# A change to a kernel

A Trainium2 kernel in Tile for eight cores. Each change is traced through the code before it is run; then its result is given, and at the end why.

## The inputs

From the reference program:

~~~python
D_MODEL = 1024
BATCH = 1
SEQ = 512
DEPTH = 2
GRID_W = 64
CTX_LEN = 256
MIX_W = D_MODEL
N_MIXERS = 4
GROUP_W = MIX_W // N_MIXERS
HEAD_DIM = 64
A_HEADS = GROUP_W // HEAD_DIM
A_KV_HEADS = A_HEADS // 2
A_WINDOW = 128
A_BLOCK = 128
B_CHUNK = 128
B_GROUPS = 4
B_GROUP_W = GROUP_W // B_GROUPS
C_POOLS = (2, 4, 8, 16)
C_GROUP_W = GROUP_W // len(C_POOLS)
D_HEADS = GROUP_W // HEAD_DIM
D_WIN_ROWS = 8
D_WIN_COLS = 16
FF_DIM = ((8 * D_MODEL + 3 * 256 - 1) // (3 * 256)) * 256
ROPE_BASE = 10000.0
NORM_EPS = 1e-6
NEG_INF = -1e30
IN_WIDTHS = (A_HEADS * HEAD_DIM, A_KV_HEADS * HEAD_DIM, A_KV_HEADS * HEAD_DIM,
             GROUP_W, GROUP_W,
             GROUP_W,
             D_HEADS * HEAD_DIM, D_HEADS * HEAD_DIM, D_HEADS * HEAD_DIM)
IN_TOTAL = sum(IN_WIDTHS)
kernel_name = "hymba_style_hybrid_dit_block"
_drawn_inputs = setup_float32
def setup_float32(seed: int = 0) -> dict:
    key = jax.random.key(0)
    ks = jax.random.split(key, 24)
    f32 = jnp.float32
    def nrm(k, shape, s):
        return jax.random.normal(k, shape, f32) * s
    D, L = D_MODEL, DEPTH
    return {
        "x": nrm(ks[0], (BATCH, SEQ, D), 1.0),
        "c": nrm(ks[1], (BATCH, D), 1.0),
        "ctx": nrm(ks[2], (BATCH, CTX_LEN, D), 1.0),
        "c_ctx": nrm(ks[3], (D,), 1.0),
        "w_mod": nrm(ks[4], (L, D, 6 * D), 0.5 * D ** -0.5),
        "b_mod": nrm(ks[5], (L, 6 * D), 0.02),
        "g_mix": 1.0 + nrm(ks[6], (L, D), 0.05),
        "g_ffn": 1.0 + nrm(ks[7], (L, D), 0.05),
        "w_in": nrm(ks[8], (L, D, IN_TOTAL), D ** -0.5),
        "w_out": nrm(ks[9], (L, MIX_W, D), MIX_W ** -0.5),
        "a_q_gain": 1.0 + nrm(ks[10], (L, HEAD_DIM), 0.05),
        "a_k_gain": 1.0 + nrm(ks[11], (L, HEAD_DIM), 0.05),
        "a_sink": nrm(ks[12], (L, A_HEADS), 0.5),
        "b_v_gain": 1.0 + nrm(ks[13], (L, GROUP_W), 0.05),
        "b_w_s": nrm(ks[14], (L, B_GROUPS, B_CHUNK, B_CHUNK), B_CHUNK ** -0.5),
        "b_b_s": 1.0 + nrm(ks[15], (L, B_GROUPS, B_CHUNK), 0.02),
        "c_w_pool": nrm(ks[16], (L, len(C_POOLS), C_GROUP_W, C_GROUP_W), C_GROUP_W ** -0.5),
        "c_scale": 1.0 + nrm(ks[17], (L, GROUP_W), 0.1),
        "d_q_gain": 1.0 + nrm(ks[18], (L, HEAD_DIM), 0.05),
        "d_k_gain": 1.0 + nrm(ks[19], (L, HEAD_DIM), 0.05),
        "d_rpb": nrm(ks[20], (L, D_HEADS, 2 * D_WIN_ROWS - 1, 2 * D_WIN_COLS - 1), 0.1),
        "w_gate": nrm(ks[21], (L, D, FF_DIM), D ** -0.5),
        "w_up": nrm(ks[22], (L, D, FF_DIM), D ** -0.5),
        "w_down": nrm(ks[23], (L, FF_DIM, D), FF_DIM ** -0.5),
    }
def setup_float32(seed=0):
    import zlib
    import numpy as np
    out = dict(_drawn_inputs(seed))
    spreads = {}
    factors = {'ctx': 2.943,
     'g_mix': 3.296,
     'g_ffn': 2.693,
     'a_q_gain': 8.0,
     'a_k_gain': 8.0,
     'a_sink': 8.0,
     'b_v_gain': 7.296,
     'b_b_s': 8.0,
     'c_scale': 3.061,
     'd_q_gain': 8.0,
     'd_k_gain': 8.0,
     'd_rpb': 39.765}
    for name, (base, spread) in spreads.items():
        noise = np.random.default_rng([zlib.crc32(name.encode()), seed]).standard_normal(out[name].shape)
        drawn = base * np.exp(spread * noise) if base else spread * noise
        out[name] = __import__('jax').numpy.asarray(drawn.astype(out[name].dtype))
    for name, factor in factors.items():
        out[name] = (out[name] * factor).astype(out[name].dtype)
    return out
def setup_inputs():
    return {k: jnp.asarray(v).astype(jnp.bfloat16) for k, v in setup_float32(0).items()}
~~~

## The kernel

This version passes the check below. Parts that the changes do not touch are left out, as marked.

~~~python
import numpy as np
import concourse.bass as bass
from concourse import mybir
BF = mybir.dt.bfloat16
F32 = mybir.dt.float32
AF = mybir.ActivationFunctionType
OP = mybir.AluOpType
AXL = mybir.AxisListType
AX = ("core_a", "core_b", "hbm")
GRP = [list(range(8))]
NEG = -1e30
def input_shard_spec():
    return {
        "x": (None, AX, None),
        "ctx": (None, AX, None),
        "c": (None, AX),
        "c_ctx": (AX,),
        "w_mod": (None, AX, None),
        "w_gate": (None, None, AX),
        "w_up": (None, None, AX),
        "w_down": (None, AX, None),
    }
def _bf(a):
    import ml_dtypes
    return np.ascontiguousarray(a.astype(ml_dtypes.bfloat16))
# ... lines 26 to 54 left out
    add = np.zeros((2, 128, 896))
    add[0] = np.where(np.abs(j[None, :] - 384 - p[:, None]) <= 128, 0.0, NEG)
    cq = p % 64
    ck = j % 64
    st = np.clip(cq - 8, 0, 48)
    ok = (ck[None, :] >= st[:, None]) & (ck[None, :] < st[:, None] + 16)
    mul[1] = ok
    add[1] = np.where(ok, 0.0, NEG)
# ... lines 63 to 75 left out
    pc = np.zeros((8, 128, 8), np.float32)
# ... lines 77 to 85 left out
def kernel(tc, ins, outs):
    nc = tc.nc
    T = {k: nc.inline_tensor(v, name="tab_" + k) for k, v in _tables().items()}
    from contextlib import ExitStack
    with ExitStack() as es:
        W = es.enter_context(tc.sbuf_pool(name="W", bufs=1))
        A = es.enter_context(tc.sbuf_pool(name="A", bufs=1))
        A2 = es.enter_context(tc.sbuf_pool(name="A2", bufs=2))
        PB = es.enter_context(tc.psum_pool(name="PB", bufs=2))
        PP = es.enter_context(tc.psum_pool(name="PP", bufs=2))
        PC = es.enter_context(tc.psum_pool(name="PC", bufs=2))
        dram = es.enter_context(tc.tile_pool(name="dram", bufs=1, space=bass.MemoryType.DRAM))
        def big():
            return PB.tile([128, 1024], F32, name="S")
        def sp(dt=F32):
            return PP.tile([128, 512 if dt == F32 else 1024], dt, name="pt")
        def sc(dt=F32):
            return PC.tile([128, 512 if dt == F32 else 1024], dt, name="bc")
        def exch(pairs, mode, stream=None, after=()):
            with ExitStack() as st:
                for t in after:
                    st.enter_context(tc.issue_after(t.ins))
                with tc.collective(replica_groups=GRP, shared_outs=[o for o, _, _ in pairs], sems=len(pairs), stream=stream) as cc:
                    for i, (o, s, pat) in enumerate(pairs):
                        inc = cc.remote_dma_broadcast_einops(o, s, remote_sem=cc.sems[i], sizes={"j": 4} if "(j p)" in pat else None, **{mode: pat})
                    for i, (o, s, pat) in enumerate(pairs):
                        cc.wait_inc(cc.sems[i], inc, acquire=[o])
                    return cc.last_trigger
        SYNC = mybir.DependencyInfo(mybir.DependencyClass.Sync, mybir.DependencyReason.DATA)
        gate = [None]
        def ld(out, in_, eng=None):
            d = (eng or nc.sync).dma_start(out=out, in_=in_)
            if gate[0] is not None:
                tc.add_manual_dep(d.ins, gate[0].ins.name, SYNC, reason="bulk load behind the exchange")
            return d
        pidS = nc.sync.partition_id()
# ... lines 122 to 124 left out
        c2 = W.tile([128, 2], BF, name="c2")
        nc.sync.dma_start(out=c2[:, 0:1], in_=ins["c"].rearrange("o d -> d o"))
        nc.scalar.dma_start(out=c2[:, 1:2], in_=ins["c_ctx"][:].rearrange("(d o) -> d o", o=1))
        wm0 = W.tile([128, 6144], BF, name="wm0", tag="wm")
        nc.sync.dma_start(out=wm0[:, 0:2048], in_=ins["w_mod"][0, :, 0:2048])
        cst = W.tile([128, 896], BF, name="cst")
        ident, ones, oblk, flip, rot = [cst[:, i * 128:(i + 1) * 128] for i in range(5)]
        sel = cst[0:4, 640:896].rearrange("p (a b) -> p a b", a=2)
        xsh = W.tile([96, 1024], BF, name="xsh")
        nc.scalar.dma_start(out=xsh[0:64, :], in_=ins["x"][0])
        nc.scalar.dma_start(out=cst[:, 0:256], in_=T["cst"][:, 0:256])
        nc.scalar.dma_start(out=xsh[64:96, :], in_=ins["ctx"][0])
        vecr = W.tile([128, 128], BF, name="vecr")
        cs2 = W.tile([128, 2, 512], F32, name="cs2")
        cosT, sinT = cs2[:, 0, :], cs2[:, 1, :]
        pct = W.tile([128, 8], F32, name="pct")
        band = W.tile([128, 4, 96], BF, name="band")
        msk = W.tile([128, 2, 896], BF, name="msk")
        mulT, addT = msk[:, 0, :], msk[:, 1, :]
        vec2r = W.tile([16, 128], BF, name="vec2r")
        wqkv = [W.tile([128, 8, 192], BF, name=f"wqkv{l}") for l in range(2)]
        wbc = {}
        wo = {}
        wg = [W.tile([128, 8, 352], BF, name=f"wg{l}") for l in range(2)]
        wu = [W.tile([128, 8, 352], BF, name=f"wu{l}") for l in range(2)]
        wd = [W.tile([128, 3, 1024], BF, name=f"wd{l}") for l in range(2)]
        wpool = [W.tile([128, 2, 128], BF, name=f"wpool{l}") for l in range(2)]
        wsr = [W.tile([96, 4, 128], BF, name=f"wsr{l}") for l in range(2)]
        bsr = [W.tile([4, 96], BF, name=f"bsr{l}") for l in range(2)]
        rp = W.tile([15, 2, 128], BF, name="rp")
        scr = dram.tile([2 * 16 * 128], BF, name="scr")
        rT = [W.tile([128, 896], BF, name=f"rT{l}") for l in range(2)]
        skr = W.tile([128, 2, 4], BF, name="skr")
        qoff = pidS * 64 + typ * 1024
        koff = typ * (pidS * 64 + 1280) + (1 - typ) * ((pidS // 2) * 64 + 256)
        voff = typ * (pidS * 64 + 1536) + (1 - typ) * ((pidS // 2) * 64 + 384)
        qoff, koff, voff = [nc.sync.snap(nc.s_assert_within(v, 0, 1984)) for v in (qoff, koff, voff)]
        def load_qkv(l):
            wi = ins["w_in"][l].rearrange("(k p) f -> p k f", p=128)
            ld(wqkv[l][:, :, 0:64], wi[:, :, bass.ds(qoff, 64)])
            ld(wqkv[l][:, :, 64:128], wi[:, :, bass.ds(koff, 64)])
            if l:
                load_v(l)
        def load_v(l):
            ld(wqkv[l][:, :, 128:192], ins["w_in"][l].rearrange("(k p) f -> p k f", p=128)[:, :, bass.ds(voff, 64)])
        def load_uv(l):
            wbc[l] = W.tile([128, 8, 768], BF, name=f"wbc{l}", tag="wbc")
            for h in (1, 0):
                ld(wbc[l][:, :, 256 * h:256 * h + 256], ins["w_in"][l].rearrange("(k p) f -> p k f", p=128)[:, :, 512 + 256 * h:768 + 256 * h])
        def load_c(l):
            ld(wbc[l][:, :, 512:768], ins["w_in"][l].rearrange("(k p) f -> p k f", p=128)[:, :, 1024:1280])
        def load_rpb():
            nc.vector.memset(rp[:], 0.0)
            nc.gpsimd.dma_start(out=rp[:, :, 48:79], in_=ins["d_rpb"][:, bass.ds(pidG % 4, 1)].rearrange("l h a b -> (h a) l b"))
        def load_rT(l, eng):
            for r2 in range(2):
                o = l * 2048 + (1 - r2) * 128
                src = scr[o:o + 1]
                src = bass.AP(tensor=src.tensor, offset=src.offset, ap=[[1, 64], [128, 14], [1, 64]])
                ld(rT[l][r2 * 64:(r2 + 1) * 64, :].rearrange("p (m c) -> p m c", c=64), src, eng)
        def load_small(l):
            ws = ins["b_w_s"][l]
            ld(wsr[l][0:64], ws[:, bass.ds((pidS % 2) * 64, 64), :].rearrange("g p q -> p g q"))
            ld(wsr[l][64:96], ws[:, bass.ds((pidS % 4) * 32, 32), :].rearrange("g p q -> p g q"))
            ld(bsr[l][:, 0:64], ins["b_b_s"][l][:, bass.ds((pidS % 2) * 64, 64)])
            ld(bsr[l][:, 64:96], ins["b_b_s"][l][:, bass.ds((pidS % 4) * 32, 32)])
            nc.gpsimd.memset(wpool[l][:], 0.0)
            for g2 in range(2):
                ld(wpool[l][g2 * 64:(g2 + 1) * 64, :, g2 * 64:(g2 + 1) * 64],
                   ins["c_w_pool"][l].rearrange("(a b) c d -> b c a d", b=2)[g2])
        def load_out(l):
            wo[l] = W.tile([128, 8, 1024], BF, name=f"wo{l}", tag="wo")
            w = ins["w_out"][l]
            ld(wo[l][:, 4:8, :], w[256:768, :].rearrange("(k p) n -> p k n", p=128))
            for half, base in ((0, 0), (1, 768)):
                v = w[base:base + 256, :].rearrange("(R j p) n -> j R p n", R=4, j=4)
                for j in range(4):
                    ld(wo[l][half * 64:(half + 1) * 64, j, :], v[j])
        def load_gu(l):
            ld(wg[l][:], ins["w_gate"][l].rearrange("(k p) f -> p k f", p=128))
            ld(wu[l][:], ins["w_up"][l].rearrange("(k p) f -> p k f", p=128))
        def load_dn(l):
            ld(wd[l][:, 0:2, :], ins["w_down"][l][0:256].rearrange("(k p) f -> p k f", p=128))
            ld(wd[l][0:96, 2, :], ins["w_down"][l][256:352])
        nc.vector.memset(vec2r[:], 0.0)
        load_rpb()
        csr = A.tile([128, 2, 72], F32, name="csr", tag="gx")
        ld(csr[:].rearrange("p a b -> p (a b)"), T["cs"][bass.ds(typ, 1)].rearrange("o p f -> (o p) f"))
        ld(vecr[0:96, :], ins["b_mod"].rearrange("l (k p) -> (l k) p", p=128))
        ld(vecr[96:112, :], ins["g_mix"].rearrange("l (k p) -> (l k) p", p=128))
        ld(vecr[112:128, :], ins["g_ffn"].rearrange("l (k p) -> (l k) p", p=128))
        ld(vec2r[10:12, 0:64], ins["a_q_gain"][:, :])
        ld(vec2r[10:12, 64:128], ins["a_k_gain"][:, :])
        ld(vec2r[12:14, 0:64], ins["d_q_gain"][:, :])
        ld(vec2r[12:14, 64:128], ins["d_k_gain"][:, :])
        ld(vec2r[2:6, :], ins["c_scale"].rearrange("l (k p) -> (l k) p", p=128))
        ld(vec2r[6:10, :], ins["b_v_gain"].rearrange("l (k p) -> (l k) p", p=128))
        ld(cst[:, 256:896], T["cst"][:, 256:896])
        ld(pct[:], T["pc"][bass.ds(pidS, 1)].rearrange("o p f -> (o p) f"))
        sk_ap = ins["a_sink"][:, :]
        ld(skr[:], bass.AP(tensor=sk_ap.tensor, offset=sk_ap.offset, ap=[[0, 128], [4, 2], [1, 4]]))
        ENG = mybir.EngineType
        es.enter_context(tc.manual_schedule(engines={ENG.PE, ENG.Activation, ENG.DVE, ENG.SP}))
        qk = {}
        for tag, Tn in (("x", 512), ("c", 256)):
            qk[tag] = [W.tile([128, Tn], BF, name=f"{a}T{tag}") for a in "qk"]
            for t in qk[tag]:
                nc.vector.memset(t[64:128], 0.0)
        one1 = W.tile([128, 64], BF, name="one1")
        nc.vector.memset(one1[:], 1.0)
        epst = W.tile([128, 1], F32, name="epst")
        nc.vector.memset(epst[:], 1e-6)
        act = nc.scalar.activation
        V = nc.vector
        mm = nc.tensor.matmul
        def lnexp():
            return nc.scalar.preload_act_table_set("natural_log_exp_and_others")
        EPS = 1e-6
        GC = float(np.sqrt(2.0 / np.pi))
        HS = [slice(0, 4), slice(4, 8)]
        last = [None]
        def send(pairs, mode, stream=None):
            last[0] = exch(pairs, mode, stream, after=[last[0]] if last[0] is not None else ())
            return last[0]
        mod = [W.tile([128, 6, 8, 2], F32, name=f"mod{l}") for l in range(2)]
        def modulation(l, wm, s0, s1):
            return mod_send(l, mod_mm(wm, s0, s1), s0, s1)
        def mod_mm(wm, s0, s1):
            n = (s1 - s0) * 8
            ps = sp()
            for i in range(n):
                m = s0 * 8 + i
                mm(ps[:, 2 * i:2 * i + 2], wm[:, m * 128:(m + 1) * 128], cs[:], start=True, stop=True)
            return ps
        def mod_send(l, ps, s0, s1):
            n = (s1 - s0) * 8
            mp = A.tile([128, 2 * n], F32, name=f"mp{l}{s0}", tag="mp")
            V.tensor_copy(mp[:], ps[:, 0:2 * n])
            mg = A.tile([128, 8, 2 * n], F32, name=f"mg{l}{s0}", tag="mg")
            return mg, send([(mg[:], mp[:], "R p f -> S p R f")], "repeat", stream="m")
        def mod_finish(l, mg, s0, s1):
            n = (s1 - s0) * 8
            md = mod[l][:, s0:s1].rearrange("p s k v -> p (s k v)")
            V.tensor_reduce(md, mg[:].rearrange("p r f -> p f r"), AXL.X, OP.add)
            mv = mod[l][:, s0:s1].rearrange("p s k v -> p (s k) v")
            b = vec[:, l * 48 + s0 * 8:l * 48 + s1 * 8].unsqueeze(2).to_broadcast([128, n, 2])
            V.tensor_add(mv, mv, b)
            for s, gb in ((1, 96), (4, 112)):
                if s0 <= s < s1:
                    v = mod[l][:, s]
                    g = vec[:, gb + l * 8:gb + l * 8 + 8].unsqueeze(2).to_broadcast([128, 8, 2])
                    V.scalar_tensor_tensor(v, v, 1.0, g, OP.add, OP.mult)
        def bc(l, s, v, n, h):
            return mod[l][:, s, 4 * h:4 * h + 4, v].unsqueeze(2).to_broadcast([128, 4, n])
        class Norm:
            def __init__(self, l, xt, n, s_sh, s_sc, tag, pads=False, early=False):
                self.l, self.xt, self.n, self.s_sh, self.s_sc, self.tag, self.pads, self.early = l, xt, n, s_sh, s_sc, tag, pads, early
                self.v = 0 if n == 64 else 1
                self.a = A.tile([128, 8, n], F32, name=f"na{self.v}")
                self.sq = A.tile([128, 8, n], BF, name=f"sq{self.v}")
                self.r = A2.tile([128, n], F32, name=f"r{self.v}")
                self.hT = A.tile([128, 8, n], BF, name=f"hT{tag}")
            def half(self, h):
                ks = HS[h]
                act(self.sq[:, ks], self.xt[:, ks], AF.Square)
                if not self.early:
                    e = nc.gpsimd if self.v == 0 else nc.vector
                    e.tensor_tensor(self.a[:, ks], self.xt[:, ks], bc(self.l, self.s_sc, self.v, self.n, h), OP.mult)
            def sums(self):
                ps = sp()
                for k in range(8):
                    mm(ps[:, 0:self.n], ones, self.sq[:, k, :], start=k == 0, stop=k == 7)
                act(self.r[:], ps[:, 0:self.n], AF.Ln, bias=epst[:])
                act(self.r[:], self.r[:], AF.Exp, scale=-0.5)
            def rb(self):
                return self.r[:].unsqueeze(1).to_broadcast([128, 4, self.n])
            def pre(self):
                for h, ks in enumerate(HS):
                    e = nc.gpsimd if self.v == 0 and h else V
                    e.tensor_tensor(self.a[:, ks], self.xt[:, ks], self.rb(), OP.mult)
            def fin(self):
                n, v = self.n, self.v
                H = [A.tile([128, 4, 16 + 8 * n], BF, name=f"H{self.tag}{h}") for h in range(2)]
                prs = []
                for h, ks in enumerate(HS):
                    in1 = bc(self.l, self.s_sc, v, n, h) if self.early else self.rb()
                    V.tensor_tensor(self.a[:, ks], self.a[:, ks], in1, OP.mult)
                    V.tensor_tensor(self.hT[:, ks], self.a[:, ks], bc(self.l, self.s_sh, v, n, h), OP.add)
                    if self.pads:
                        nc.gpsimd.memset(H[h][:, :, 0:8], 0.0)
                        nc.gpsimd.memset(H[h][:, :, 8 + 8 * n:16 + 8 * n], 0.0)
                    prs.append((H[h][:, :, 8:8 + 8 * n], self.hT[:, ks, :], "R p k t -> S p k (R t)"))
                tr = send(prs, "repeat", stream="c" if v else None)
                return self.hT, H, tr
        vec2 = W.tile([128, 16], F32, name="vec2")
        def prep_gain(l, d):
            gq = W.tile([128, 1], F32, name=f"gq{l}")
            g2 = W.tile([128, 1], F32, name=f"g2{l}")
            V.tensor_mul(gq[:], vec2[:, 10 + l:11 + l], pct[:, 5:6])
            V.tensor_mul(g2[:], vec2[:, 12 + l:13 + l], pct[:, 6:7])
            V.tensor_add(gq[:], gq[:], g2[:])
            V.tensor_scalar_mul(gq[0:64], gq[0:64], 0.125)
            rg = W.tile([128, 128], BF, name=f"rg{l}")
            V.tensor_scalar_mul(rg[:], rot, gq[:])
            d.update(gq=gq, rg=rg)
        def prep_bias(l, d):
            TT = W.tile([128, 896], BF, name=f"TT{l}")
            e = V if l else nc.gpsimd
            e.tensor_tensor(TT[:], rT[l][:], mulT, OP.mult)
            if l:
                V.tensor_tensor(TT[:], TT[:], addT, OP.add)
            d.update(TT=TT)
        def prep_sink(l, d):
            skf = W.tile([128, 1], F32, name=f"skf{l}")
            sk = W.tile([128, 1], BF, name=f"sk{l}")
            t4 = W.tile([128, 4], F32, name=f"t4{l}")
            V.tensor_tensor(t4[:], skr[:, l, :], pct[:, 0:4], OP.mult)
            V.tensor_reduce(skf[:], t4[:], AXL.X, OP.add)
            V.tensor_add(sk[:], skf[:], pct[:, 4:5])
            d.update(sk=sk)
        def prep_bc(l, d):
            wsT = W.tile([128, 4, 96], BF, name=f"wsT{l}")
            tp = PB.tile([128, 2048], BF, name="S")
            for g in range(4):
                nc.tensor.transpose(tp[:, g * 96:(g + 1) * 96], wsr[l][:, g, :], ident[0:96, 0:96])
            nc.scalar.copy(wsT[:].rearrange("p g t -> p (g t)"), tp[:, 0:384])
            bsb = W.tile([128, 2, 96], F32, name=f"bsb{l}")
            ps = big()
            for gp in range(2):
                mm(ps[:, gp * 96:(gp + 1) * 96], sel[:, gp, :], bsr[l][:], start=True, stop=True)
            nc.scalar.copy(bsb[:].rearrange("p g t -> p (g t)"), ps[:, 0:192])
            d.update(wsT=wsT, bsb=bsb)
        class QK:
            def __init__(self, l, H, n, pr, tag):
                self.l, self.H, self.n, self.pr = l, H, n, pr
                self.ss = {}
                Tn = 8 * n
                self.ps = [big(), big()] if n == 64 else [sp()]
                self.sq = A.tile([128, Tn], BF, name=f"qsq{n}")
                self.sd = A.tile([128, Tn], F32, name=f"qsd{n}")
                self.q, self.k = qk[tag]
                if n == 64:
                    self.qn = A.tile([128, Tn], BF, name="qn")
                    self.t1 = A.tile([128, Tn], F32, name="t1")
            def p(self, i):
                return self.ps[i][:, 0:256]
            def proj(self, i, ks=range(8)):
                for k in ks:
                    mm(self.p(i), wqkv[self.l][:, k, 0:128], self.H[k // 4][:, k % 4, 8 + 256 * i:264 + 256 * i], start=k == 0, stop=k == 7)
            def square(self, i):
                c = slice(256 * i, 256 * i + 256)
                act(self.sq[:, c], self.p(i), AF.Square)
                if self.n == 64:
                    nc.scalar.copy(self.qn[:, c], self.p(i))
                    V.scalar_tensor_tensor(self.t1[:, c], self.p(i), self.pr["gq"][:], cosT[:, c], OP.mult, OP.mult)
            def sums(self, i):
                c = slice(256 * i, 256 * i + 256)
                ss = self.ss[i] = sp() if self.n == 64 else self.ps[i]
                mm(ss[:, 256:512], oblk, self.sq[:, c], start=True, stop=True)
                if self.n == 64:
                    mm(ss[:, 0:256], self.pr["rg"][:], self.qn[:, c], start=True, stop=True)
                act(self.sd[:, c], ss[:, 256:512], AF.Ln, bias=epst[:])
                act(self.sd[:, c], self.sd[:, c], AF.Exp, scale=-0.5)
            def rope(self, i):
                c = slice(256 * i, 256 * i + 256)
                t2 = A2.tile([128, 256], F32, name="t2")
                V.tensor_tensor(t2[:], self.ss[i][:, 0:256], sinT[:, c], OP.mult)
                V.tensor_tensor(self.t1[:, c], self.t1[:, c], t2[:], OP.add)
            def fin(self, i):
                c = slice(256 * i, 256 * i + 256)
                if self.n == 64:
                    V.tensor_tensor(self.k[0:64, c], self.t1[64:128, c], self.sd[64:128, c], OP.mult)
                    (nc.gpsimd if self.l else V).tensor_tensor(self.q[0:64, c], self.t1[0:64, c], self.sd[0:64, c], OP.mult)
                else:
                    gq = self.pr["gq"]
                    V.scalar_tensor_tensor(self.k[0:64, c], self.p(i)[64:128], gq[64:128], self.sd[64:128, c], OP.mult, OP.mult)
            def finq(self):
                V.scalar_tensor_tensor(self.q[0:64, :], self.p(0)[0:64], self.pr["gq"][0:64], self.sd[0:64, :], OP.mult, OP.mult)
        def v_proj(l, H, n, tag, late=False, v=None):
            nt = 8 * n // 128
            ps = sc()
            for t in range(nt):
                for k in range(8):
                    mm(ps[:, t * 64:(t + 1) * 64], H[k // 4][:, k % 4, 8 + 128 * t:136 + 128 * t],
                       wqkv[l][:, k, 128:192], start=k == 0, stop=k == 7)
            if not late:
                v = A.tile([128, nt, 64], BF, name=f"v{tag}")
            return v, lambda: V.tensor_copy(v[:].rearrange("p a b -> p (a b)"), ps[:, 0:nt * 64])
        class Att:
            def __init__(self, pr, q, kts, vts, TT, asrc, n):
                self.pr, self.q, self.kts, self.vts, self.TT, self.asrc, self.n = pr, q, kts, vts, TT, asrc, n
                self.nk = sum(w for _, w in kts)
                self.S_, self.st, self.P, self.pt, self.PT, self.D, self.rb, self.O = {}, {}, {}, {}, {}, {}, {}, {}
            def S(self, i, js=None):
                if i not in self.S_:
                    self.S_[i] = big() if self.n == 64 else sc()
                S = self.S_[i]
                o = 0
                for j, (kT, w) in enumerate(self.kts):
                    if js is None or j in js:
                        hasb = self.TT is not None and j == 0
                        if hasb:
                            b0 = 384 - 128 * i
                            mm(S[:, o:o + w], flip, self.TT[:, b0:b0 + w], start=True, stop=False)
                        mm(S[:, o:o + w], self.q[:, i * 128:(i + 1) * 128], kT[:, 0:w], start=not hasb, stop=True)
                    o += w
                if js is None or len(self.kts) - 1 in js:
                    mm(S[:, o:o + 1], ident, self.pr["sk"][:], start=True, stop=True)
            def mx(self, i):
                st = self.st[i] = A.tile([128, 4], F32, name=f"st{i}")
                V.tensor_reduce(st[:, 0:1], self.S_[i][:, 0:self.nk + 1], AXL.X, OP.max, negate=True)
            def ex(self, i):
                st, nk = self.st[i], self.nk
                P = self.P[i] = A2.tile([128, nk + 1], BF, name=f"P{self.n}")
                act(P[:], self.S_[i][:, 0:nk + 1], AF.Exp, bias=st[:, 0:1], accum_out=st[:, 1:2])
            def T(self, i):
                nkt = self.nk // 128
                pt = self.pt[i] = sp(BF) if self.n == 64 else PB.tile([128, 2048], BF, name="S")
                P = self.P[i]
                for kt in range(nkt):
                    nc.tensor.transpose(pt[:, kt * 128:(kt + 1) * 128], P[:, kt * 128:(kt + 1) * 128], ident)
                self.PT[i] = [A2.tile([128, nkt // 2, 128], BF, name=f"PT{self.n}{h}") for h in range(2)]
            def cp(self, i, h):
                if h >= 2:
                    pv = self.pt[i][:, 0:self.nk].rearrange("p (a b) -> p a b", b=128)
                    for g in range(2):
                        (V.tensor_copy if h == 2 else nc.scalar.copy)(self.PT[i][g][:], pv[:, 3 * g:3 * g + 3])
                    return
                nkt = self.nk // 128
                hs = slice(0, nkt // 2) if h == 0 else slice(nkt // 2, nkt)
                pv = self.pt[i][:, 0:self.nk].rearrange("p (a b) -> p a b", b=128)
                (nc.scalar.copy if h else V.tensor_copy)(self.PT[i][h][:], pv[:, hs])
            def dv(self, *js):
                for i in js:
                    V.reciprocal(self.st[i][:, 2:3], self.st[i][:, 1:2])
                for i in js:
                    D = self.D[i] = A2.tile([128, 128], BF, name="D")
                    V.tensor_scalar_mul(D[:], ident, self.st[i][:, 2:3])
            def pv(self, i, late=False):
                O = self.O[i] = sc() if self.n == 64 else big()
                for kt, (v, vi) in enumerate(self.vts):
                    mm(O[0:64, 0:128], v[:, vi, :], self.PT[i][2 * kt // len(self.vts)][:, kt % (len(self.vts) // 2), :], start=kt == 0, stop=kt == len(self.vts) - 1)
                mm(O[0:64, 128:256], one1[:], self.D[i][:], start=True, stop=True)
                if not late:
                    self.den(i)
            def den(self, i):
                O = self.O[i]
                rb = self.rb[i] = A2.tile([64, 128], F32, name="rb")
                (V.tensor_copy if self.n == 64 and i < 1 else nc.scalar.copy)(rb[:], O[0:64, 128:256])
            def out(self, i):
                nd = 128 // self.n
                V.tensor_tensor(self.asrc[:, i * nd:(i + 1) * nd, :], self.O[i][0:64, 0:128].rearrange("p (s t) -> p s t", s=nd),
                                self.rb[i][:].rearrange("p (s t) -> p s t", s=nd), OP.mult)
            def send(self, tag):
                att = A.tile([128, 4, self.n], BF, name=f"att{tag}", tag=f"att{self.n}")
                tr = send([(att[:], self.asrc[:], "R (j p) S t -> S (R p) j t")], "rearrange", stream="c" if self.n == 32 else None)
                return att, tr
        class Mix:
            def __init__(self, l, pr, hT, H, n):
                self.l, self.pr, self.hT, self.H, self.n = l, pr, hT, H, n
                self.o = 0 if n == 64 else 64
                self.gx = A.tile([128, 256 + 2 * n], F32, name=f"gx{n}", tag="gx")
                self.g = A.tile([128, 256 + 2 * n], F32, name=f"gv{n}", tag=f"gv{n}")
            def uv(self):
                l, n, H = self.l, self.n, self.H
                dv = 2 if n == 64 else 4
                ps = self.ps = sc()
                for k in range(8):
                    mm(ps[:, 0:256], H[k // 4][:, k % 4, bass.ds((pidT // dv) * 128 + 8, 128)], wbc[l][:, k, 256:512], start=k == 0, stop=k == 7)
                if n == 32:
                    self.u()
            def u(self):
                l, n, ps = self.l, self.n, self.ps
                for m in range(2):
                    for k in range(8):
                        mm(ps[:, 256 + m * n:256 + m * n + n], wbc[l][:, k, m * 128:(m + 1) * 128], self.hT[:, k, :], start=k == 0, stop=k == 7)
            def raw(self):
                ps = self.ps[:, 0:256 + 2 * self.n]
                nc.scalar.copy(self.gx[:], ps)
                act(self.g[:], ps, AF.Square)
            def p1(self, e):
                e.tensor_scalar(self.g[:], self.g[:], -2 * 0.044715 * GC, -2 * GC, OP.mult, OP.add)
                e.tensor_tensor(self.g[:], self.g[:], self.gx[:], OP.mult)
            def p1b(self):
                V.tensor_scalar_min(self.g[:], self.g[:], 43.0)
            def sig(self, i):
                if i == 1:
                    act(self.g[:], self.g[:], AF.Ln, bias=1.0)
                else:
                    act(self.g[:], self.g[:], AF.Exp, scale=1.0 if i == 0 else -1.0)
            def p2(self, e):
                for c in (slice(0, 256), slice(256, 256 + 2 * self.n)):
                    e.tensor_tensor(self.g[:, c], self.g[:, c], self.gx[:, c], OP.mult)
            def c(self):
                w = self.n + 16
                cps = sp() if self.n == 64 else big()
                for k in range(8):
                    mm(cps[0:w, 0:256], self.H[k // 4][:, k % 4, bass.ds(pidT * self.n, w)], wbc[self.l][:, k, 512:768], start=k == 0, stop=k == 7)
                self.cin = A.tile([w, 256], BF, name=f"cin{w - 16}")
                nc.scalar.copy(self.cin[:], cps[0:w, 0:256])
            def ln1(self):
                bs = A.tile([128, 6], F32, name=f"bst{self.n}")
                V.bn_stats(bs[:], self.g[:, 0:256])
                mv = A.tile([128, 4], F32, name=f"bmv{self.n}")
                V.bn_aggr(mv[:, 0:2], bs[:])
                self.mv = mv
            def ln2(self):
                mv = self.mv
                act(mv[:, 2:3], mv[:, 1:2], AF.Ln, bias=epst[:])
                act(mv[:, 3:4], mv[:, 2:3], AF.Exp, scale=-0.5)
            def vhat(self):
                mv = self.mv
                vh = self.vh = A.tile([128, 256], BF, name=f"vh{self.n}")
                V.tensor_scalar(vh[:], self.g[:, 0:256], mv[:, 0:1], mv[:, 3:4], OP.subtract, OP.mult)
            def pool(self):
                n, o = self.n, self.o
                pps = big()
                for g in range(4):
                    mm(pps[(g % 2) * 64:(g % 2) * 64 + 64, (g // 2) * n:(g // 2) * n + n],
                       self.cin[:, g * 64:(g + 1) * 64], band[0:n + 16, g, o:o + n], start=True, stop=True)
                pT = self.pT = A.tile([128, 2, n], BF, name=f"pT{n}")
                nc.scalar.copy(pT[:].rearrange("p a b -> p (a b)"), pps[:, 0:2 * n])
            def zp(self):
                l, n = self.l, self.n
                ops_ = (sc() if n == 64 else big())[:, 0:2 * n]
                for gp in range(2):
                    mm(ops_[:, gp * n:gp * n + n], wpool[l][:, gp, :], self.pT[:, gp, :], start=True, stop=True)
                mb = self.mb = A.tile([128, 4, n], BF, name=f"mb{n}")
                for gp in range(2):
                    act(mb[:, 2 + gp, :], ops_[:, gp * n:gp * n + n], AF.Copy, scale=vec2[:, 2 + 2 * l + gp:3 + 2 * l + gp])
            def z(self):
                l, n, o = self.l, self.n, self.o
                zv = (sp() if n == 64 else big())[:, 0:2 * n].rearrange("p (m t) -> p m t", m=2)
                for g in range(4):
                    mm(zv[(g % 2) * 64:(g % 2) * 64 + 64, g // 2, :], self.vh[:, g * 64:(g + 1) * 64],
                       self.pr["wsT"][:, g, o:o + n], start=True, stop=True)
                mb = self.mb
                zt = A.tile([128, 2, n], F32, name=f"zt{n}", tag="gx")
                for gp in range(2):
                    V.scalar_tensor_tensor(zt[:, gp, :], zv[:, gp, :], vec2[:, 6 + 2 * l + gp:7 + 2 * l + gp],
                                           self.pr["bsb"][:, gp, o:o + n], OP.mult, OP.add)
                V.tensor_tensor(mb[:, 0:2, :], zt[:], self.g[:, 256:256 + 2 * n].rearrange("p (m t) -> p m t", m=2), OP.mult)
        class Out:
            def __init__(self, l, mb, xt, n, tag):
                self.l, self.mb, self.xt, self.n = l, mb, xt, n
                self.v = 0 if n == 64 else 1
                self.x1 = A.tile([128, 8, n], F32, name=f"x1{tag}", tag=f"x1{n}")
                self.ps = [big()[:, 0:4 * n].rearrange("p (d t) -> p d t", d=4) for _ in range(2)]
            def mbpart(self, kks):
                for h in range(2):
                    for d in range(4):
                        dt = 4 * h + d
                        for kk in kks:
                            mm(self.ps[h][:, d], wo[self.l][:, kk, dt * 128:(dt + 1) * 128], self.mb[:, kk - 4, :],
                               start=kk == 6 and d == 0, stop=False, skip_group_check=True)
            def attpart(self, att, h):
                for d in range(4):
                    dt = 4 * h + d
                    for kk in range(4):
                        mm(self.ps[h][:, d], wo[self.l][:, kk, dt * 128:(dt + 1) * 128], att[:, kk, :], start=False, stop=kk == 3, skip_group_check=True)
                ks = HS[h]
                V.tensor_tensor(self.x1[:, ks], self.ps[h], bc(self.l, 2, self.v, self.n, h), OP.mult)
                V.tensor_tensor(self.x1[:, ks], self.x1[:, ks], self.xt[:, ks], OP.add)
        class FFN:
            def __init__(self, l, H, n, xt, chunks=None):
                self.l, self.H, self.n, self.xt = l, H, n, xt
                self.v = 0 if n == 64 else 1
                self.Tn = 8 * n
                self.av = A.tile([128, 3, self.Tn], BF, name=f"act{n}")
                self.x2 = A.tile([128, 8, n], F32, name="x2x" if n == 64 else "x2c")
                self.chunks = chunks or [[0, 1, 2, 3], [4, 5, 6, 7]]
                self.dst = []
                self.ps = {}
                self.t = {}
            def up(self, f, w):
                M = 128 if f < 2 else 96
                if self.n == 64:
                    p = self.ps[f, w] = sc() if w else sp()
                elif w:
                    p = self.ps[f, 1] = self.pair[:, 256:512]
                else:
                    self.pair = sc()
                    p = self.ps[f, 0] = self.pair[:, 0:256]
                wt = (wg, wu)[w][self.l]
                for k in range(8):
                    mm(p[0:M, 0:self.Tn], wt[:, k, f * 128:f * 128 + M], self.H[k // 4][:, k % 4, 8:8 + self.Tn], start=k == 0, stop=k == 7)
            def up2(self, f):
                p = [sp(), sc()]
                for h in range(2):
                    for w in range(2):
                        self.ps[f, w] = p[w]
                        for k in range(4 * h, 4 * h + 4):
                            mm(p[w][:, 0:self.Tn], (wg, wu)[w][self.l][:, k, f * 128:(f + 1) * 128], self.H[h][:, k % 4, 8:8 + self.Tn], start=k == 0, stop=k == 7)
            def silu(self, f):
                M = 128 if f < 2 else 96
                t = self.t[f] = A2.tile([128, self.Tn], BF, name=f"sg{self.n}")
                act(t[0:M], self.ps[f, 0][0:M, 0:self.Tn], AF.Silu)
            def gate(self, f):
                M = 128 if f < 2 else 96
                V.tensor_tensor(self.av[0:M, f, :], self.ps[f, 1][0:M, 0:self.Tn], self.t[f][0:M], OP.mult)
            def down(self, c, d):
                ch = self.chunks[c]
                if d == 0:
                    self.src = A.tile([128, 8, len(ch), self.n], BF, name=f"ds{self.n}{c}", tag=f"ds{self.n}{c}" if c < 2 else f"ds32{c - 2}")
                dt = ch[d]
                ps = sp() if d % 2 else sc()
                for f in range(3):
                    M = 128 if f < 2 else 96
                    mm(ps[:, 0:self.Tn], wd[self.l][0:M, f, dt * 128:(dt + 1) * 128], self.av[0:M, f, :], start=f == 0, stop=f == 2)
                (nc.scalar.copy if d % 2 else V.tensor_copy)(self.src[:, :, d, :], ps[:, 0:self.Tn].rearrange("p (s t) -> p s t", s=8))
            def a2a(self, c):
                dst = A.tile([128, 8, len(self.chunks[c]), self.n], BF, name=f"dd{self.n}{c}", tag=f"dd{self.n}{c}" if c < 2 else f"dd32{c - 2}")
                self.dst.append(dst)
                return send([(dst[:], self.src[:], "R p S d t -> S p R d t")], "rearrange",
                            stream="c" if self.n == 32 else (None, "b", "d", "e")[c])
            def reduce(self, c, dst=None):
                ch = self.chunks[c]
                n, x2, dc = self.n, self.x2, len(ch)
                ps = big()
                for r in range(8):
                    mm(ps[:, 0:dc * n], ident, self.dst[c][:, r].rearrange("p d t -> p (d t)"), start=r == 0, stop=r == 7)
                for o in range(0, dc, 4):
                    ks = slice(ch[o], ch[o] + min(4, dc))
                    m = ks.stop - ks.start
                    g = mod[self.l][:, 5, ks, self.v].unsqueeze(2).to_broadcast([128, m, n])
                    V.tensor_tensor(x2[:, ks], ps[:, o * n:(o + m) * n].rearrange("p (d t) -> p d t", d=m), g, OP.mult)
                    V.tensor_tensor(x2[:, ks] if dst is None else dst, x2[:, ks], self.xt[:, ks], OP.add)
        def warm(n, alloc=sc):
            ps = alloc()
            for _ in range(n):
                mm(ps[:, 0:512], ident, cst[:, 0:512], start=True, stop=True)
        cs = W.tile([128, 2], BF, name="cs")
        act(cs[:], c2[:], AF.Silu)
        lnexp()
        mg, trm = modulation(0, wm0, 0, 2)
        nc.scalar.dma_start(out=scr[:].rearrange("(l a b) -> a l b", l=2, a=16)[0:15], in_=rp[:])
        for i in range(2):
            with tc.issue_after(trm.ins):
                nc.gpsimd.tensor_tensor(cs2[:, i, :].rearrange("p (a b) -> p a b", a=8), csr[:, i, 0:8].unsqueeze(2).to_broadcast([128, 8, 64]),
                                        csr[:, i, 8:72].unsqueeze(1).to_broadcast([128, 8, 64]), OP.add)
        xT = A.tile([128, 8, 64], F32, name="xT0")
        xTc = A.tile([128, 8, 32], F32, name="xT0c")
        tp = sc(BF)
        for k in range(8):
            nc.tensor.transpose(tp[:, k * 96:(k + 1) * 96], xsh[:, k * 128:(k + 1) * 128], ident[0:96, 0:96])
        tv = tp[:, 0:768].rearrange("p (k t) -> p k t", k=8)
        V.tensor_copy(xT[:], tv[:, :, 0:64])
        V.tensor_copy(xTc[:], tv[:, :, 64:96])
        nx = Norm(0, xT, 64, 0, 1, "x", True, True)
        ncx = Norm(0, xTc, 32, 0, 1, "c", True, True)
        for h in range(2):
            nx.half(h)
        for h in range(2):
            ncx.half(h)
        nx.sums()
        ncx.sums()
        tp = sc(BF)
        nc.tensor.transpose(tp[:, 0:128], vecr[:], ident)
        vec = W.tile([128, 128], F32, name="vec")
        V.tensor_copy(vec[:], tp[:, 0:128])
        tp = sc(BF)
        nc.tensor.transpose(tp[:, 0:16], vec2r[:], ident[0:16, 0:16])
        prs = [dict(), dict()]
        warm(15)
        nx.pre()
        mod_finish(0, mg, 0, 2)
        hTx, Hx, trx = nx.fin()
        V.tensor_copy(vec2[:], tp[:, 0:16])
        prep_gain(0, prs[0])
        ncx.pre()
        hTc, Hc, trc = ncx.fin()
        gate[0] = trm
        load_qkv(0)
        gate[0] = trx
        prep_sink(0, prs[0])
        load_v(0)
        load_rT(0, nc.sync)
        ld(msk[:].rearrange("p a b -> p (a b)"), T["msk"][bass.ds(typ, 1)].rearrange("o p f -> (o p) f"))
        load_uv(0)
        gate[0] = trc
        load_c(0)
        ld(wm0[:, 2048:6144], ins["w_mod"][0, :, 2048:6144])
        load_small(0)
        ld(band[:].rearrange("p a b -> p (a b)"), T["band"][bass.ds(pidS, 1)].rearrange("o p g f -> (o p) (g f)"))
        load_out(0)
        nop = lambda: None
        def qkv(l, Hx, Hc, hTx, pr):
            qx = QK(l, Hx, 64, pr, "x")
            for h in range(2):
                for i in range(2):
                    qx.proj(i, range(4 * h, 4 * h + 4))
                    if h:
                        qx.square(i)
            for i in range(2):
                qx.sums(i)
            for i in range(2):
                qx.rope(i)
                qx.fin(i)
            vx, cx = v_proj(l, Hx, 64, "x")
            qc = QK(l, Hc, 32, pr, "c")
            qc.proj(0)
            qc.square(0)
            qc.sums(0)
            if l == 0:
                warm(5)
            qc.fin(0)
            cx()
            if l == 0:
                V.tensor_tensor(pr["TT"][:], pr["TT"][:], addT, OP.add)
                qc.finq()
            vc = A.tile([128, 2, 64], BF, name="vc")
            mx = Mix(l, pr, hTx, Hx, 64)
            mx.uv()
            vts = [(vc, i) for i in range(2)]
            at = Att(pr, qx.q, [(qx.k, 512), (qc.k, 256)], [(vx, i) for i in range(4)] + vts, pr["TT"], asrc, 64)
            return at, qc, vts, mx, lambda: v_proj(l, Hc, 32, "c", True, vc)[1]()
        def attention(at, mx, vcf, f):
            at.S(0)
            mx.u()
            mx.raw()
            mx.p1(nc.gpsimd)
            at.S(1)
            at.mx(0)
# ... lines 748 to 766 left out
            at.dv(0, 1)
            at.pv(0, True)
            at.cp(2, 2)
            mx.sig(2)
            mx.p2(nc.gpsimd)
            at.pv(1, True)
            at.den(0)
            at.out(0)
            at.T(3)
            at.den(1)
            at.dv(2, 3)
            at.cp(3, 2)
            at.out(1)
            f()
            mx.ln1()
            at.pv(2)
            mx.ln2()
            at.out(2)
            mx.pool()
            mx.vhat()
            at.pv(3)
            at.out(3)
        pr = prs[0]
        prep_bias(0, pr)
        asrc = A.tile([64, 8, 64], BF, name="asrc")
        asrcc = A.tile([64, 8, 32], BF, name="asrcc")
        at, qc, vcl, mx, vcf = qkv(0, Hx, Hc, hTx, pr)
        atc = Att(pr, qc.q, [(qc.k, 256)], vcl, None, asrcc, 32)
        later = []
        def f0():
            later.append(modulation(0, wm0, 2, 6)[0])
            prep_bc(0, pr)
        attention(at, mx, vcf, f0)
        wm1 = W.tile([128, 6144], BF, name="wm1", tag="wm")
        def load_wm1(h):
            ld(wm1[:, h * 2048:(h + 1) * 2048], ins["w_mod"][1, :, h * 2048:(h + 1) * 2048])
        att, tra = at.send("x0")
        mx.zp()
        mx.z()
        warm(2)
        gate[0] = tra
        load_gu(0)
        ox = Out(0, mx.mb, xT, 64, "x0")
        ox.mbpart((6, 7))
        ox.mbpart((4, 5))
        mod_finish(0, later[0], 2, 6)
        atc.S(0)
        atc.S(1)
        for i in range(2):
            atc.mx(i)
            atc.ex(i)
        nx = Norm(0, ox.x1, 64, 3, 4, "x")
        for h in range(2):
            ox.attpart(att, h)
            nx.half(h)
        mxc = Mix(0, pr, hTc, Hc, 32)
        mxc.uv()
        nx.sums()
        mxc.raw()
        _, H2x, trx = nx.fin()
        gate[0] = trx
        for h in range(3):
            load_wm1(h)
# ... lines 830 to 834 left out
        mxc.p1b()
        prep_gain(1, prs[1])
        prep_sink(1, prs[1])
        mxc.sig(0)
        mxc.sig(1)
        mxc.sig(2)
        mxc.p2(V)
        mxc.ln1()
        mxc.ln2()
        mxc.vhat()
        fx = FFN(0, H2x, 64, ox.x1)
        warm(10)
        fx.up2(0)
        fx.silu(0)
# ... lines 849 to 852 left out
        fx.up(1, 0)
        fx.gate(0)
        for i in range(2):
            atc.pv(i)
            atc.out(i)
        attc, _ = atc.send("c0")
        fx.silu(1)
        prep_bias(1, prs[1])
        mxc.c()
        fx.up(1, 1)
# ... lines 863 to 866 left out
        mxc.z()
        fx.gate(1)
        mod_finish(1, mg1, 0, 6)
        fx.up(2, 0)
# ... lines 871 to 874 left out
        ncx = Norm(0, oc.x1, 32, 3, 4, "c")
# ... lines 876 to 883 left out
        gate[0] = trc
# ... lines 885 to 888 left out
        def up_x(fx, f):
            fx.up(f, 0)
            fx.silu(f)
            fx.up(f, 1)
            fx.gate(f)
        def down(F):
            for c, ch in enumerate(F.chunks):
                for d in range(len(ch)):
                    F.down(c, d)
                F.a2a(c)
        def up_c(f):
            fc.up(f, 0)
            fc.up(f, 1)
            fc.silu(f)
            fc.gate(f)
# ... lines 904 to 912 left out
        nx = Norm(1, fx.x2, 64, 0, 1, "x", True)
# ... lines 914 to 924 left out
        hTx, Hx, trx = nx.fin()
        warm(3)
        fc.reduce(0)
        ncx = Norm(1, fc.x2, 32, 0, 1, "c")
# ... lines 929 to 935 left out
        gate[0] = trc
# ... lines 937 to 939 left out
        pr = prs[1]
        warm(2)
        at, _, _, mx, vcf = qkv(1, Hx, Hc, hTx, pr)
# ... lines 943 to 945 left out
        gate[0] = tra
# ... lines 947 to 953 left out
        nx = Norm(1, ox.x1, 64, 3, 4, "x")
# ... lines 955 to 967 left out
        gate[0] = None
        ogs = []
        xbs = []
        def red(c):
            xbs.append(A2.tile([128, 2, 64], BF, name="xb"))
            fx.reduce(c, xbs[c][:])
        def fin(c):
            tp = sc(BF)
            for k in range(2):
                nc.tensor.transpose(tp[0:64, k * 128:(k + 1) * 128], xbs[c][:, k, :], ident)
            osrc = A2.tile([64, 256], BF, name="osrc")
            (nc.scalar.copy if c < 3 else V.tensor_copy)(osrc[:], tp[0:64, 0:256])
            og = W.tile([64, 8, 256], BF, name=f"og{c}", tag=("wm", "wo", "wbc", "wg0")[c])
            send([(og[:], osrc[:], "R p f -> S p R f")], "repeat", stream=("o", "p", "q", "r")[c])
            ogs.append(og)
# ... lines 983 to 993 left out
~~~

## The check

Each version is built for the chip and then run in the instruction-level simulator with its race detector on. The run must end, and the outputs must be finite and agree with the reference within bounds. A version can fail by a data race, a semaphore race, a deadlock, NaN or inf, wrong values, a read of memory that it has not written, or a refusal by the build. The simulator fills memory that was never written with NaN and refuses most reads of bytes that still belong to an earlier tile. Tile gives a tile its slot at its first write; tiles of one tag take their slots in the order in which the code first writes them, while other ready work may be reordered; a deadlock over slots is found when the kernel is built. The race detector takes semaphore waits and drains, with what follows from them, as order. Queue order serves between TensorE's matmuls and transposes, except in the row-tile case below; on another engine it does not order a compute instruction's write after an earlier compute instruction's read, whatever the distance. It also counts as data races, when nothing orders them, two engines on one PSUM bank and 32-partition quadrant, reads included; two matmuls from different row tiles of one tiling mode into one bank and quadrant; and two Pool instructions in which different Q7 cores both read or both write the same 16 partitions, the cores being counted from each operand's start partition. A wait on an engine's compute instruction covers its earlier compute instructions. Most reads of SBUF or PSUM bytes last written under another tensor's name are refused, padding included.

## Change 1, to the kernel above

~~~diff
--- before.py
+++ after.py
@@ -213,16 +213,6 @@
         ld(vecr[0:96, :], ins["b_mod"].rearrange("l (k p) -> (l k) p", p=128))
         ld(vecr[96:112, :], ins["g_mix"].rearrange("l (k p) -> (l k) p", p=128))
         ld(vecr[112:128, :], ins["g_ffn"].rearrange("l (k p) -> (l k) p", p=128))
-        ld(vec2r[10:12, 0:64], ins["a_q_gain"][:, :])
-        ld(vec2r[10:12, 64:128], ins["a_k_gain"][:, :])
-        ld(vec2r[12:14, 0:64], ins["d_q_gain"][:, :])
-        ld(vec2r[12:14, 64:128], ins["d_k_gain"][:, :])
-        ld(vec2r[2:6, :], ins["c_scale"].rearrange("l (k p) -> (l k) p", p=128))
-        ld(vec2r[6:10, :], ins["b_v_gain"].rearrange("l (k p) -> (l k) p", p=128))
-        ld(cst[:, 256:896], T["cst"][:, 256:896])
-        ld(pct[:], T["pc"][bass.ds(pidS, 1)].rearrange("o p f -> (o p) f"))
-        sk_ap = ins["a_sink"][:, :]
-        ld(skr[:], bass.AP(tensor=sk_ap.tensor, offset=sk_ap.offset, ap=[[0, 128], [4, 2], [1, 4]]))
         ENG = mybir.EngineType
         es.enter_context(tc.manual_schedule(engines={ENG.PE, ENG.Activation, ENG.DVE, ENG.SP}))
         qk = {}
@@ -394,10 +384,12 @@
                 c = slice(256 * i, 256 * i + 256)
                 if self.n == 64:
                     V.tensor_tensor(self.k[0:64, c], self.t1[64:128, c], self.sd[64:128, c], OP.mult)
-                    (nc.gpsimd if self.l else V).tensor_tensor(self.q[0:64, c], self.t1[0:64, c], self.sd[0:64, c], OP.mult)
                 else:
                     gq = self.pr["gq"]
                     V.scalar_tensor_tensor(self.k[0:64, c], self.p(i)[64:128], gq[64:128], self.sd[64:128, c], OP.mult, OP.mult)
+            def finx(self, i):
+                c = slice(256 * i, 256 * i + 256)
+                (nc.gpsimd if self.l else V).tensor_tensor(self.q[0:64, c], self.t1[0:64, c], self.sd[0:64, c], OP.mult)
             def finq(self):
                 V.scalar_tensor_tensor(self.q[0:64, :], self.p(0)[0:64], self.pr["gq"][0:64], self.sd[0:64, :], OP.mult, OP.mult)
         def v_proj(l, H, n, tag, late=False, v=None):
@@ -459,7 +451,10 @@
                     V.reciprocal(self.st[i][:, 2:3], self.st[i][:, 1:2])
                 for i in js:
                     D = self.D[i] = A2.tile([128, 128], BF, name="D")
-                    V.tensor_scalar_mul(D[:], ident, self.st[i][:, 2:3])
+                    if self.n == 64 and i >= 2:
+                        act(D[:], ident, AF.Copy, scale=self.st[i][:, 2:3])
+                    else:
+                        V.tensor_scalar_mul(D[:], ident, self.st[i][:, 2:3])
             def pv(self, i, late=False):
                 O = self.O[i] = sc() if self.n == 64 else big()
                 for kt, (v, vi) in enumerate(self.vts):
@@ -676,25 +671,36 @@
             nx.half(h)
         for h in range(2):
             ncx.half(h)
-        nx.sums()
-        ncx.sums()
         tp = sc(BF)
         nc.tensor.transpose(tp[:, 0:128], vecr[:], ident)
         vec = W.tile([128, 128], F32, name="vec")
         V.tensor_copy(vec[:], tp[:, 0:128])
-        tp = sc(BF)
-        nc.tensor.transpose(tp[:, 0:16], vec2r[:], ident[0:16, 0:16])
+        mod_finish(0, mg, 0, 2)
+        nx.sums()
+        ncx.sums()
         prs = [dict(), dict()]
         warm(15)
         nx.pre()
-        mod_finish(0, mg, 0, 2)
         hTx, Hx, trx = nx.fin()
-        V.tensor_copy(vec2[:], tp[:, 0:16])
-        prep_gain(0, prs[0])
         ncx.pre()
         hTc, Hc, trc = ncx.fin()
         gate[0] = trm
         load_qkv(0)
+        gate[0] = None
+        ld(vec2r[10:12, 0:64], ins["a_q_gain"][:, :])
+        ld(vec2r[10:12, 64:128], ins["a_k_gain"][:, :])
+        ld(vec2r[12:14, 0:64], ins["d_q_gain"][:, :])
+        ld(vec2r[12:14, 64:128], ins["d_k_gain"][:, :])
+        ld(vec2r[2:6, :], ins["c_scale"].rearrange("l (k p) -> (l k) p", p=128))
+        ld(vec2r[6:10, :], ins["b_v_gain"].rearrange("l (k p) -> (l k) p", p=128))
+        ld(cst[:, 256:896], T["cst"][:, 256:896])
+        ld(pct[:], T["pc"][bass.ds(pidS, 1)].rearrange("o p f -> (o p) f"))
+        sk_ap = ins["a_sink"][:, :]
+        ld(skr[:], bass.AP(tensor=sk_ap.tensor, offset=sk_ap.offset, ap=[[0, 128], [4, 2], [1, 4]]))
+        tp = sc(BF)
+        nc.tensor.transpose(tp[:, 0:16], vec2r[:], ident[0:16, 0:16])
+        V.tensor_copy(vec2[:], tp[:, 0:16])
+        prep_gain(0, prs[0])
         gate[0] = trx
         prep_sink(0, prs[0])
         load_v(0)
@@ -717,20 +723,24 @@
                         qx.square(i)
             for i in range(2):
                 qx.sums(i)
-            for i in range(2):
-                qx.rope(i)
-                qx.fin(i)
-            vx, cx = v_proj(l, Hx, 64, "x")
             qc = QK(l, Hc, 32, pr, "c")
+            qx.rope(0)
+            qx.fin(0)
+            qx.finx(0)
+            qx.rope(1)
             qc.proj(0)
             qc.square(0)
             qc.sums(0)
+            vx, cx = v_proj(l, Hx, 64, "x")
             if l == 0:
-                warm(5)
+                warm(3)
+            qx.fin(1)
             qc.fin(0)
+            if l == 0:
+                V.tensor_tensor(pr["TT"][:], pr["TT"][:], addT, OP.add)
+            qx.finx(1)
             cx()
             if l == 0:
-                V.tensor_tensor(pr["TT"][:], pr["TT"][:], addT, OP.add)
                 qc.finq()
             vc = A.tile([128, 2, 64], BF, name="vc")
             mx = Mix(l, pr, hTx, Hx, 64)
@@ -780,12 +790,12 @@
             f()
             mx.ln1()
             at.pv(2)
-            mx.ln2()
             at.out(2)
             mx.pool()
+            at.pv(3)
+            mx.ln2()
+            at.out(3)
             mx.vhat()
-            at.pv(3)
-            at.out(3)
         pr = prs[0]
         prep_bias(0, pr)
         asrc = A.tile([64, 8, 64], BF, name="asrc")
~~~

### Trace

**1. Hunks in order.**
- H1 removes from the early block the loads of `vec2r` rows 2 to 13, `cst[:, 256:896]`, `pct` and `skr`.
- H2 splits the query product of `QK.fin` (n = 64) into `finx`.
- H3 makes `D` for i = 2, 3 of the 64-wide attention on ScalarE (`act(..., AF.Copy, scale=...)`), tag `D` of A2.
- H4 moves `nx.sums`, `ncx.sums` and `mod_finish` around the `vec` transpose (tags `pt`, `bc`), and places the H1 loads, the `vec2r` transpose, `vec2` and `prep_gain` after both `fin` calls and `load_qkv(0)`, with `gate[0] = None`.
- H5 reorders `qkv`: `qc` is built earlier, `v_proj` comes after `qc.sums`, `warm(5)` becomes `warm(3)`, and `fin`/`finx` are interleaved.
- H6 moves `mx.ln2` after `at.pv(3)`, and `mx.vhat` last.

**2. Moved loads: who reads each buffer before its new place?**
- `vec2r`: the memset stays early. Its only printed reader is `nc.tensor.transpose(tp[:, 0:16], vec2r[:], ...)`, which moved too and follows the loads. Rows 0, 1, 14 and 15 hold the memset's zeros. Closed.
- `pct`: `prep_gain` reads columns 5 and 6, and `prep_sink` reads 0 to 4. Both come after `ld(pct[:], ...)`.
- `skr`: `prep_sink(0, ...)` comes after its load.
- `vec2`: `prep_gain` reads it right after `V.tensor_copy(vec2[:], tp[:, 0:16])`.

**3. `cst[:, 256:896]`: is any column from 256 up read before the new place?**
The layout is `cst[:, i * 128:(i + 1) * 128]`: ident 0:128, ones 128:256, oblk 256:384, flip 384:512, rot 512:640, sel 640:896. The one early load is `nc.scalar.dma_start(out=cst[:, 0:256], in_=T["cst"][:, 0:256])`, which writes ident and ones only.

Readers between that load and the new one, in code order:
- The `xsh` transposes read ident[0:96, 0:96]: written.
- The `vecr` transpose reads ident: written.
- `nx.sums` and `ncx.sums` read `ones`, 128:256: written.
- `warm(15)` executes `mm(ps[:, 0:512], ident, cst[:, 0:512], start=True, stop=True)`. The moving operand is 512 columns, 0 to 511. Columns 256 to 511, which are oblk and flip, are not written by any printed line ahead of it.

All fifteen trips read the same operand: trip 0, trip 7 and trip 14 each stream 256 written and 256 unwritten columns over all 128 partitions. In bytes per partition that is 512 of the operand's 1024.

**4. Could the load nevertheless land before `warm(15)`?**
The load is issued on SP, and the SP queue could reach it early. Yet `ld(cst[:, 256:896], ...)` now stands after `warm(15)` in the code. The dependency record goes by code order, so the matmul's read of 256:512 precedes an overlapping write, and the load gets a write-after-read edge. The load must wait for those matmuls; no schedule puts it first. PE is also in `manual_schedule`, so `warm(15)` keeps its place ahead of the `vec2r` transpose.

Could another tile have left finite data there? `cst` is a `W` tile with bufs=1, a tag of its own and one write region so far. Nothing printed wrote columns 256:512 under the name `cst`, and bytes of another name would be refused as well. The simulator holds NaN in never-written bytes.

**5. Does it matter that the `warm` result is discarded?**
`ps` of `warm` has no reader, so no output receives the NaN. That does not excuse the operand read: the check names a read of memory that the kernel has not written. The matmul also sums over partitions, so `ps[:, 256:512]` becomes NaN, an effect of the same read. The read comes first, so the finding is an uninitialised read, certain on every schedule. Before the change the load of 256:896 stood in the early block, ahead of every `warm`.

**6. H4, remaining order.**
`mod_finish(0, mg, 0, 2)` reads `vec`, and `V.tensor_copy(vec[:], tp[:, 0:128])` is now directly ahead of it; the three `vecr` loads remain early. `nx.fin` needs `mod[0]`, written by `mod_finish` before it. `nx.half` with `early=True` skips the `mod` product. `sums` uses `pt`: the `mod_mm` tile is read by `mp`'s copy earlier, so its slot frees without a later instruction. Nothing circular appears.

**7. H5: a slot cycle on `pt` or `bc`?**
PP has two slots. `qx.sums(0)` and `qx.sums(1)` take both; `qc.proj(0)` writes the third tile and needs `ss[0]` free. The readers of `ss[0]` are the Ln in `sums(0)` and the product in `rope(0)`, which precede `qc.proj` in the code and need only earlier PE work. So that wait is met.
PC: `v_proj` takes one slot and `warm(3)` the next; the `warm(3)` tile has no reader, so its slot frees for `mx.uv` after its own matmuls, and the v slot is freed by `cx()`, which precedes `mx.uv` in the code. In layer 1 `finx` runs on Pool with SBUF operands only: `t1`, `sd`, `q`. Legal.
`finx(1)` precedes the `at.S` calls, so every query column is written before scores are taken.

**8. H3 and H6.**
`act(D[:], ident, AF.Copy, scale=self.st[i][:, 2:3])` has a [128,1] fp32 pointer scale, which the ScalarE page of the Trainium skill permits; the reciprocal that writes it is in the loop just above. The `D` tag has two slots; D(2) waits for `pv(0)`, issued earlier, and D(3) for `pv(1)`. `vhat` reads `mv[:, 3:4]` after `ln2`, and `mx.z()` reads `vh` after `attention` returns. Part of `attention` is left out; the printed lines show no fault here.

**9. Weighing.**
The remaining hunks hold on the printed lines. The one certain fault is `warm(15)` reading `cst[:, 256:512]` before the only line that fills it, early in the kernel and on every schedule. NaN on the way is the same fault seen one step later, so it ranks second. The forecast is a refusal for a read of never-written memory.

Verdict before the run: it reads memory that it has not written, or goes out of bounds (chance of passing: 4 in 100).

### Result

The version read memory that it had not written, or went out of bounds.

~~~text
concourse.bass_interp.WorkerFailure: Worker process crashed during simulation: 1 (exit code 1), 2 (exit code 1), 3 (exit code 1), 4 (exit code 1), 5 (exit code 1), 6 (exit code 1), 7 (exit code 1), 8 (exit code 1)
Worker 1 raised RuntimeError: Attempt to read data for sbuf tensor cst_125 (id: 8) accessed memory that's partially uninitialized
(The other workers' errors are in this exception's `raised`, and on stderr.)
~~~

## Trying a fix

Step 3 found it: the message's tensor `cst_125`, partially uninitialized on all 8 workers, is `cst`, whose columns 256 to 511 `warm(15)` streams before the moved load. The repair must put that load, ungated, ahead of `warm(15)`; the other moved loads already precede their readers.

~~~diff
--- before.py
+++ after.py
@@ -680,4 +680,5 @@
         ncx.sums()
         prs = [dict(), dict()]
+        ld(cst[:, 256:896], T["cst"][:, 256:896])
         warm(15)
         nx.pre()
@@ -694,5 +695,4 @@
         ld(vec2r[2:6, :], ins["c_scale"].rearrange("l (k p) -> (l k) p", p=128))
         ld(vec2r[6:10, :], ins["b_v_gain"].rearrange("l (k p) -> (l k) p", p=128))
-        ld(cst[:, 256:896], T["cst"][:, 256:896])
         ld(pct[:], T["pc"][bass.ds(pidS, 1)].rearrange("o p f -> (o p) f"))
         sk_ap = ins["a_sink"][:, :]
~~~

`warm(15)` now waits for the load that fills `cst[:, 256:896]`, and `rot`, `oblk`, `flip` and `sel` are filled ahead of their readers. `gate[0]` is still None there, and the load overlaps no earlier read, so it adds no circular wait. No tile or byte is added. The remaining risk is a second fault in the reordered `qkv` or in left-out lines of `attention`, which the early stop would have hidden; the printed order shows none. Chance of passing: 87 in 100.

The patched version passed the check.

The run confirms the cause and the order; it was not made on a chip. The patch cures the read at its source. It gives up the late place of this one load, for which `warm(15)` now waits. Neither hunk ran alone. The cause's "on all 8 workers" goes too far for the tensor: the `cst_125` line is Worker 1's, and of the others only the crash is printed. Its "must" goes too far as well: moving `warm(15)` behind the late load would also remove this read, but that was not run.

## Why change 1 failed

The rule that decides the case comes from the check: a plain matmul's read of memory that the kernel has not written is refused, even where the result is discarded. Before the change these lines were protected by the load's place in the early block, ahead of every `warm` in the code, so that the matmul waited for the load.

On a chip (not run) the stale bytes would enter only the `ps` of `warm`, which nothing reads and whose next user starts afresh with `start=True` or a transpose, so no output would change: only the checker objects.

The trace in hindsight. Steps 3 and 4 decided it, and both hold.

Step 7 goes too far in "need only earlier PE work": the product in `rope(0)` also reads `sinT`, which Pool writes. That write stands earlier in the code too, so the conclusion on the slots stands.

The patched version keeps the rest of the change, so its pass supports steps 2, 6, 7 and 8 on the moved small loads, the slots, `D` on ScalarE and the later `ln2`. Step 8 rested partly on the left-out lines of `attention`, and said so.

To carry over. When a table load is moved later, check each reader of every column it fills, including warm-up matmuls whose results are thrown away and which slice the tile by column numbers, across several of its named parts.
